# A change to a kernel

A Trainium2 kernel in raw Bass. Each change is traced through the code before it is run; then its result is given, and at the end why.

## The inputs

From the reference program:

~~~python
D_MODEL = 1024
BATCH = 1
SEQ = 512
DEPTH = 2
N_EVEN = (DEPTH + 1) // 2
N_ODD = DEPTH // 2
HGRN_HEADS = 4
HGRN_DK = 128
HGRN_DV = 128
HGRN_QK_WIDTH = HGRN_HEADS * HGRN_DK
HGRN_V_WIDTH = HGRN_HEADS * HGRN_DV
HGRN_CHUNK = 32
S5_WIDTH = D_MODEL // 2
S5_GROUP = 16
S5_GROUPS = S5_WIDTH // S5_GROUP
S5_STATE = 64
EVEN_PROJ = 2 * HGRN_QK_WIDTH + 2 * HGRN_V_WIDTH + S5_WIDTH
EVEN_MIX = HGRN_V_WIDTH + S5_WIDTH
GDN_HEADS = 8
GDN_DK = 128
GDN_DV = 128
GDN_QK = GDN_HEADS * GDN_DK
GDN_V = GDN_HEADS * GDN_DV
GDN_CONV = 4
GDN_CHUNK = 64
ODD_PROJ = 2 * GDN_QK + 2 * GDN_V + 2 * GDN_HEADS
PEER_HEADS = 8
PEER_NKEYS = 128
PEER_EXPERTS = PEER_NKEYS * PEER_NKEYS
PEER_DKEY = 256
PEER_DHALF = PEER_DKEY // 2
PEER_TOPK = 16
PEER_BLOCK = 128
RMS_EPS = 1e-6
L2_EPS = 1e-6
kernel_name = 'hybrid_hgrn2_s5_gdn_peer'
~~~

The reference program's inputs, by name, type and shape:

~~~text
x: float32 [1, 512, 1024]
norm_mix_w: float32 [2, 1024]
norm_ffn_w: float32 [2, 1024]
norm_out_w: float32 [1024]
ev_in_w: float32 [1, 1024, 2560]
ev_out_w: float32 [1, 1024, 1024]
hgrn_lb: float32 [2, 512]
hgrn_gn_w: float32 [1, 128]
s5_a_re: float32 [1, 32, 64]
s5_a_im: float32 [1, 32, 64]
s5_log_dt: float32 [1, 32]
s5_b_re: float32 [1, 32, 64, 16]
s5_b_im: float32 [1, 32, 64, 16]
s5_c_re: float32 [1, 32, 16, 64]
s5_c_im: float32 [1, 32, 16, 64]
s5_d: float32 [1, 32, 16]
s5_glu_w: float32 [1, 512, 512]
od_in_w: float32 [1, 1024, 4112]
od_out_w: float32 [1, 1024, 1024]
gdn_conv_w: float32 [1, 4, 3072]
gdn_a_log: float32 [1, 8]
gdn_dt_bias: float32 [1, 8]
gdn_gn_w: float32 [1, 128]
peer_wq: float32 [2, 1024, 2048]
peer_sub_keys: float32 [2, 2, 128, 128]
peer_u: float32 [2, 16384, 1024]
peer_v: float32 [2, 16384, 1024]
~~~

## The kernel

This version passes the check below. Parts that the changes do not touch are left out, as marked.

~~~python
import math
from contextlib import ExitStack
import concourse.bass as bass
from concourse import mybir
F32 = mybir.dt.float32
I32 = mybir.dt.int32
U32 = mybir.dt.uint32
ALU = mybir.AluOpType
ACT = mybir.ActivationFunctionType
AX = mybir.AxisListType
P = 128
D = 1024
T = 512
DC = D // P
TT = T // P
HG = 4
HC = 32
NCH = T // HC
ST = 16
GH = 8
PH = 8
NK = 128
TOPK = 16
E = NK * NK
EPS = 1e-6
HGRN_SCALE = 128 ** -0.5
GDN_SCALE = 128 ** -0.5
TWO_PI_HI = 6.28125
TWO_PI_LO = 6.283185307179586 - 6.28125
ROUND = 12582912.0
LOWEST = -3.0e38
ROOT_SET = "natural_log_exp_and_others"
NS = 8
NS_LONG = 15
PAIRS = 4
HEADS = PH * TT
GT = 2 * P
ROUNDS = 2 * HEADS
ROUTE_SLOT = 9
NSLOT = 4
SMALL = [("norm_w", 5 * DC), ("s5_are", ST), ("s5_aim", ST), ("s5_ldt", ST), ("s5_d", 4),
         ("lb", 8), ("gn", 2), ("conv", 96), ("ab", 16), ("ba_w", DC * 16), ("keys", 4 * NK)]
SMALL_AT = {}
_at = 0
for _n, _w in SMALL:
    SMALL_AT[_n] = (_at, _w)
    _at += _w
NSMALL = _at
ARENA = 42888
class Chain:
    def __init__(self, eng, sem):
        self.eng, self.sem, self.base, self.k = eng, sem, 0, 0
    def link(self, ins):
        self.k += 1
        ins.then_inc(self.sem, 1)
        self.eng.wait_ge(self.sem, self.base + self.k)
QUERY_AT = {1: (226, 242, 265, 270, 201, 210, 219, 235), 2: (482, 498, 521, 526, 472, 477, 487, 492)}
def query_at(gi, q):
    if gi in QUERY_AT:
        return QUERY_AT[gi][q]
    r = (-2, 14, 30, 46)[gi] + q
    return 16 * r + (8 if r == 0 else 9 if r % 8 == 0 and r > 0 else 2)
QUERIES = sorted(((gi, q) for gi in range(4) for q in range(PH)), key=lambda x: query_at(*x))
QUERY_N = {x: n for n, x in enumerate(QUERIES)}
def kept_apart(gi, q):
    return gi in QUERY_AT and q >= 4
def head_in_at(g, hd):
    return 13 + 25 * hd if g else (-167, -152, -119, -107)[hd]
def head_at(g, hd):
    return head_in_at(1, hd) + 5 if g else (-139, -132, -112, -100)[hd]
def state_at(g, st):
    return 6 + 7 * st if g else 4 * st - 134
def proj_at(g, x):
    if x[0] != "u":
        return head_in_at(g, x[0]) + 3 * x[1]
    return 1 + 3 * x[1] if g else (-170, -155, -128, -123)[x[1]]
PROJ = [("u", i) for i in range(4)] + [(hd, j) for hd in range(HG) for j in range(4)]
PROJ_N = {(g, x): 20 * g + n for g in range(2) for n, x in enumerate(sorted(PROJ, key=lambda x: proj_at(g, x)))}
def mixed_at(g):
    return state_at(g, ST) + 2
def first_at(m):
    return (264, 524)[m]
def spread(part):
    raw, at, by = SPREAD[part]
    return lambda t: at + (t - raw) * by
SPREAD = {"even": (1, 8, 1.05), 0: (264, 264, 1.0), 1: (524, 524, 1.03)}
def back_at(m, p):
    return first_at(m) + 32 + 6 * m + 34 * p
def front_at(m, p):
    return back_at(m, p - 1) + 7 if p else first_at(m) + 11 + 6 * m
def z_at(m, c):
    if m == 0:
        return back_at(0, 3) + (14 + 1.5 * c if c < 3 else 35 + 1.5 * (c - 3))
    return first_at(1) + 11 + (2 * c if c < 4 else 10 + 2.5 * (c - 4))
def z_banks(m):
    return (0, 1, 2, 3) if m else (0, 1, 0, 1)
def gated(n):
    return n if n <= 4 else n + 4
def front_step(p):
    return 3 if p else 2.5
def out_at(gi):
    return (0, 126, z_at(0, DC) + 2, back_at(1, 3) + 34)[gi]
LONG_FROM = 46 * TOPK
def slot_of(at):
    return at % NS if at < LONG_FROM else (at - LONG_FROM) % NS_LONG
SLOT_BEFORE, SLOT_USE = {}, {}
_uses = {}
for _i in range(ROUNDS * TOPK):
    _held = _uses.setdefault(slot_of(_i), [])
    SLOT_BEFORE[_i] = _held[-1] if _held else None
    SLOT_USE[_i] = len(_held) + 1
    _held.append(_i)
def block_of(k):
    return 2 * (k // 8) + k % 2
def rows_at(t, i):
    return TOPK * PH * t + (-7, -5.5, -4, -2.5, 0.5, 2, 3.5, 5)[i]
def finish_at(t, i):
    late = {0: 28, 2: 7, 4: 12}.get(t, 0)
    return TOPK * (PH * t + 8) + (6, 7, 8.5)[i] + late
def out_step(gi):
    return (0, 2.5, 1.5, 1.5)[gi]
def out_slot(gi):
    return spread(("even", 0, 1)[gi - 1])
def g_slot(g):
    return spread("even") if g else None
def weight_order():
    todo = []
    for g in range(2):
        for x in PROJ:
            at = x[1] if x[0] == "u" else (8, 4, 12, 16)[x[1]] + x[0]
            todo.append((spread("even")(proj_at(g, x)) if g else proj_at(g, x), 1, "e_mm", PROJ_N[g, x], at))
    for gi in range(4):
        for q in range(PH):
            for c in range(2):
                todo.append((query_at(gi, q) + 1.5 * c, 0, "q_mm", QUERY_N[gi, q] * 2 + c,
                             (28, 84)[gi // 2] + 2 * q + c))
        if gi:
            for c in range(8):
                todo.append((out_slot(gi)(out_at(gi) + out_step(gi) * c), 1, "o_mm", 8 * (gi - 1) + c, (20, 76)[gi // 2] + c))
    for m in range(2):
        for p in range(4):
            for i in range(6):
                todo.append((spread(m)(front_at(m, p) + front_step(p) * i), 1, "m_mm", (4 * m + p) * 6 + i,
                             44 + 8 * (i // 2) + 2 * p + i % 2))
    todo.sort()
    return todo
WROUND = [int(x[0] // TOPK) for x in weight_order()]
WEIGHTS = [x[2:] for x in weight_order()]
WSLOT = {(x[0], x[1]): n for n, x in enumerate(WEIGHTS)}
def side_order():
    todo = [(-10, "q", 0, -1), (-9, "sc", 0, -1), (-8, "q", 0, -2), (-7, "sc", 0, -2), (4.5, "q", 0, 0), (6.7, "sc", 0, 0)]
    for gi in range(4):
        for q in range(PH):
            if gi or q > 1:
                todo += [(query_at(gi, q) + 1.5, "q", gi, q), (query_at(gi, q) + 4.5, "sc", gi, q)]
    for t in range(1, 2 * TT):
        todo += [(rows_at(t, i), "x", t, i) for i in range(8)]
    for t in range(2 * TT):
        todo += [(finish_at(t, i), "hy", t, i) for i in range(3)]
    todo.sort()
    return [x[1:] for x in todo]
SIDE = {x: n for n, x in enumerate(side_order())}
SIDE_MM = {}
_n = 0
for _x in SIDE:
    _n += _x[0] != "q"
    SIDE_MM[_x] = _n
def states_before(n):
    return 2 * min(n, 4) + max(n - 4, 0)
class Paced:
    def __init__(self, start, steps, slot=None):
        self.start, self.steps, self.slot = start, steps, slot or (lambda t: t)
        self.due = self.slot(start)
    def upto(self, now):
        while self.due <= now:
            step = next(self.steps, None)
            self.due = math.inf if step is None else self.slot(self.start + step)
def trunk(nc, xT, wall, glu_w, s5_b, s5_bt, s5_c, small, uv_tab, out):
    ctx = ExitStack()
    with ctx:
        def sb(name, shape, dt=F32):
            return ctx.enter_context(nc.sbuf_tensor(name, shape, dt))
        def sem(name):
            return ctx.enter_context(nc.semaphore(name))
        h = sb("h", [P, DC, T])
        wring = sb("wring", [P, NSLOT, DC, P])
        scr = sb("scr", [P, 4, T])
        consts = sb("consts", [P, NSMALL])
        ident = sb("ident", [P, P])
        mean_d = sb("mean_d", [P, P])
        mean_h = sb("mean_h", [P, P])
        ones = sb("ones", [P, P])
        maskc = sb("maskc", [P, P])
        mask32 = sb("mask32", [P, P])
        iota16 = sb("iota16", [P, TOPK])
        cols = sb("cols", [P, 640])
        rt = sb("rt", [P, T])
        sel = sb("sel", [P, 164])
        arena = sb("arena", [P, ARENA])
        xps = [ctx.enter_context(nc.psum_tensor(f"xps{i}", [P, 2, T], F32)) for i in range(2)]
        ps = [xps[i // 2][:, i % 2, :] for i in range(4)]
        ps += [ctx.enter_context(nc.psum_tensor(f"ps{i}", [P, T], F32)) for i in range(4, 8)]
        def region(at, *shape):
            n = 1
            for x in shape:
                n *= x
            assert at + n <= ARENA, (at, n)
            v = arena[:, at:at + n]
            if len(shape) == 2:
                return v.rearrange("p (a b) -> p a b", a=shape[0])
            if len(shape) == 3:
                return v.rearrange("p (a b c) -> p a b c", a=shape[0], b=shape[1])
            return v
        def small_in(name):
            a, w = SMALL_AT[name]
            return consts[:, a:a + w]
        norm_w = small_in("norm_w").rearrange("p (n k) -> p n k", k=DC)
        conv_w = small_in("conv").rearrange("p (c j) -> p c j", j=4)
        ba_w = small_in("ba_w").rearrange("p (k m) -> p k m", m=16)
        keys = small_in("keys").rearrange("p (l c k) -> p l c k", l=2, c=2)
        gn_col = small_in("gn")
        eps_col = cols[:, 0:1]
        tab_c, tab_s = region(28160, ST, P), region(30208, ST, P)
        bw, baw = region(32256, 2, 4, P), region(33280, 2, 4, P)
        uT = region(34304, 4, GT)
        mixh = region(35328, HG, GT)
        turn_x, turn_y, turn_b = (region(36352 + GT * i, GT) for i in range(3))
        sg = region(36352, 4, GT)
        cw = region(37640, 4, ST, 32)
        k0 = region(39688, 4, P)
        m32 = region(42632, GT)
        lanes0 = region(15872, 8 * 258)
        bT, abT = region(18432, 2, 4, P), region(19456, 2, 4, P)
        tab_t = region(20480, 2, ST * 64)
        prod = [region(22528 + T * i, ST, 32) for i in range(4)]
        bmask = region(24576, P)
        glu_w2 = [region(13824, 4, T), region(26112, 4, T)]
        hstate = scr[:, 3, :].rearrange("p (a b) -> p a b", a=HG)
        halves = scr[:, :, :].rearrange("p a (b t) -> p (a b) t", b=2)
        halves1 = region(0, DC, GT)
        first_w = [region(9728 + 1024 * c if c < 4 else 17920 + 1024 * c, DC, P) for c in range(DC)]
        first_sq2 = [region(40200 + 1024 * t, DC, P) for t in range(2)]
        turn_pair = cols[:, 480:512].rearrange("p (s w) -> p s w", w=2)
        turn_back = cols[:, 512:544].rearrange("p (s w) -> p s w", w=2)
        x_last = cols[:, 544:576].rearrange("p (s w) -> p s w", w=2)
        z_first, z_tmp = cols[:, 12:14], cols[:, 14:16]
        totH = cols[:, 576:608].rearrange("p (h c) -> p h c", h=HG)
        lbv, oml, noml = cols[:, 48:52], cols[:, 52:56], cols[:, 56:60]
        def head_buf(g, hd, i, n=GT):
            at = (40200 if g else 2432 * hd) + GT * i
            return arena[:, at:at + n]
        def head_q(g, hd):
            return head_buf(g, hd, 0)
        def head_cum(g, hd):
            return head_buf(g, hd, 1)
        def head_att(g, hd):
            return head_buf(g, hd, 2)
        def head_key(g, hd):
            return head_buf(g, hd, 4)
        def head_ke(g, hd):
            return head_buf(g, hd, 5)
        def head_kd(g, hd):
            return head_buf(g, hd, 6)
        def head_v(g, hd):
            return head_buf(g, hd, 7)
        def head_gate(g, hd):
            return head_buf(g, hd, 3)
        def head_tok(g, hd):
            return head_buf(g, hd, 4, 2 * GT).rearrange("p (x t d) -> p x t d", x=2, t=2)
        def head_state(g, hd, c):
            return head_buf(g, hd, 6, 7 * P)[:, P * c - P:P * c] if c else hstate[:, hd, :]
        def head_banks(g, hd):
            return (ps[4], ps[5]) if g == 0 and hd % 2 else (ps[0], ps[1])
        def u_bank(g, i):
            return ps[i % 2 if g else 6][:, 0:GT]
        def drive_bank(g, st):
            return ps[2 if g or st % 2 == 0 else 7][:, 0:GT]
        def lane(g, st):
            at = 258 * (st % 2) + 37120 if g else 258 * (st % 8) + 15872
            return arena[:, at:at + 258].rearrange("p (w t) -> p w t", w=2)
        def by_pairs(q):
            return uT[:, q, :].rearrange("p (t e) -> p e t", e=2)
        sc = region(0, PH + 2, 2 * NK)
        xrep = region(2560, 4, D)
        ycur = region(6656, D)
        ysq = ycur.rearrange("p (k t) -> p k t", k=DC)
        xn = region(7680, DC, GT)
        scr_all = scr[:, :, :].rearrange("p a t -> p (a t)")
        pq = scr_all[:, GT:3 * GT].rearrange("p (c t) -> p c t", c=2)
        ring = region(9728, NS, 2 * D)
        ring_more = region(28160, NS_LONG - NS, 2 * D)
        def pair_row(at, part):
            n = slot_of(at)
            row = ring[:, n, :] if n < NS else ring_more[:, n - NS, :]
            return row[:, D * part:D * part + D]
        def whole_row(at):
            n = slot_of(at)
            return ring[:, n, :] if n < NS else ring_more[:, n - NS, :]
        hm = region(26112, DC, GT)
        raw = [region(28160 + 520 * i, 520) for i in range(3)]
        conv = [region(29720 + T * i, T) for i in range(3)]
        kbT, qdT, vb, invT, negA, inv, lmT, xs, kbe, ktail = (region(31256 + T * i, T) for i in range(10))
        zT = region(36376, GH, GT)
# ... lines 304 to 325 left out
        def raw_in(i):
            return raw[i][:, 0:518].rearrange("p (e t) -> p e t", e=2)
        def heads2(x):
            return x.rearrange("p (e t) -> p e t", e=2)
        def tiles4(x):
            return x.rearrange("p (j x) -> p j x", j=4)
        def tl(j):
            return slice(P * j, P * j + P)
        def own_tokens(gi):
            return slice(GT * (gi % 2), GT * (gi % 2) + GT)
        def rcol(i, n, dt=F32):
            return cols[:, i:i + n].bitcast(dt) if dt is not F32 else cols[:, i:i + n]
# ... lines 338 to 348 left out
        def score_rows(t, q):
            if t % 2 == 0 and kept_apart(t // 2, q):
                return sc_apart[:, q - 4, :]
            return sc[:, 2 + q if t % 2 else q % 2, :]
        def in_blocks(x):
            return x.unsqueeze(1).unsqueeze(3).to_broadcast([P, 2, TOPK, 2])
# ... lines 355 to 377 left out
        def s5t(i, w):
            return tab_t[:, i, 0:ST * w].rearrange("p (a b) -> p a b", a=ST)
# ... lines 380 to 383 left out
            def load(n):
                if n >= NSLOT:
                    before = WEIGHTS[n - NSLOT]
                    sp.wait_ge(s[before[0]], before[1] + 1)
                sp.dma_start(wring[:, n % NSLOT, :, :], wall[WEIGHTS[n][2]]).then_inc(w_arrived[n % NSLOT], 16)
# ... lines 389 to 404 left out
            def store(t):
                sp.wait_ge(s["tile_normed"], t - 1)
                sp.dma_start(out[:, :, P * (t - TT):P * (t - TT) + P], ysq).then_inc(s["out_stored"], 16)
            def load_z(chunks):
                for c in chunks:
                    sp.dma_start(z_w[c], wall[68 + c]).then_inc(s["z_loaded"], 16)
# ... lines 411 to 437 left out
        def _(pool):
# ... lines 439 to 455 left out
            def gather(g, k):
                at = g * TOPK + k
                if k == 0:
                    pool.wait_ge(s["ids_ready"], g + 1)
                    if g == 0:
                        pool.wait_ge(s["first_mm"], 4)
                if at == LONG_FROM:
                    pool.wait_ge(s["xn_ready"], 4)
                if SLOT_BEFORE[at] is not None:
# ... lines 465 to 479 left out
        def _(pe):
            def norm_sum(g):
                for k in range(DC):
                    if k % 4 == 0:
                        pe.wait_ge(s["sq_ready"], 2 * g + k // 4 + 1)
                    mm = pe.matmul(ps[(2, 6)[g]][:, 0:GT], mean_d[:, :], (halves, halves1)[g][:, k, :], start=(k == 0),
                                   stop=(k == DC - 1))
                mm.then_inc(s["sum_ready"], 1)
            pe.wait_ge(s["const_pool"], 1)
            norm_sum(0)
            def second_norm():
                pe.wait_ge(s["u_ready"], 4)
                norm_sum(1)
                yield 0
            def weights(stream, count, half, o, rhs, first=True):
                n = WSLOT[stream, count]
                if half == 0:
                    pe.wait_ge(w_arrived[n % NSLOT], 16 * (n // NSLOT + 1))
                for k in range(4 * half, 4 * half + 4):
                    mm = pe.matmul(o, wring[:, n % NSLOT, k, :], rhs[k], start=(first and k == 0),
                                   stop=(k == DC - 1), skip_group_check=True)
                if half:
                    mm.then_inc(s[stream], 1)
            side = ps[7]
            def side_free(key):
                if SIDE[key]:
                    pe.wait_ge(s["side_done"], SIDE[key])
            def query(gi, q, c):
                if c == 0:
                    side_free(("q", gi, q))
                    pe.wait_ge(s["xn_ready"], gi + 1)
                for half in range(2):
                    weights("q_mm", QUERY_N[gi, q] * 2 + c, half, side[:, GT * c:GT * c + GT],
                            [xn[:, k, :] for k in range(DC)])
            def scores(gi, q):
                side_free(("sc", gi, q))
                for j in range(4):
                    mm = pe.matmul(side[:, tl(j)], pq[:, j % 2, tl(j // 2)], keys[:, gi // 2, j % 2, :],
                                   start=(j == 0), stop=(j == 3), skip_group_check=True)
                mm.then_inc(s["side_mm"], 1)
            def first_tile_rows(i):
                pe.wait_ge(s["xn_first"], 1)
                if i >= 2:
                    pe.wait_ge(s["rows_done"], i - 1)
                for k in range(4):
                    for e in range(4):
                        mm = pe.matmul(ps[i % 2][32 * e:32 * e + 32, tl(k)], xn[:, 4 * (i % 2) + k, 32 * (i // 2):32 * (i // 2) + 32],
                                       ident[:, :], start=True, stop=True, skip_group_check=True)
                mm.then_inc(s["rows_mm"], 1)
            def to_rows(t, i):
                side_free(("x", t, i))
                pe.wait_ge(s["xn_ready"], t // 2 + 1)
                at = P * (t % 2) + 32 * (i // 2)
                for k in range(4):
                    for e in range(4):
                        mm = pe.matmul(side[32 * e:32 * e + 32, tl(k)], xn[:, 4 * (i % 2) + k, at:at + 32], ident[:, :],
                                       start=True, stop=True, skip_group_check=True)
                mm.then_inc(s["side_mm"], 1)
            def across(g):
                pe.wait_ge(s["ids_found"], g + 1)
                if g:
                    pe.wait_ge(s["ids_ready"], g)
                    pe.wait_ge(s["gate_found"], g)
                for e in range(4):
                    mm = pe.matmul(ps[6][32 * e:32 * e + 32, 0:2 * TOPK], place,
                                   mine[:, :, 4 * e:4 * e + 4, :].rearrange("p x n j -> p x (n j)"), start=True,
                                   stop=True, skip_group_check=True)
                mm.then_inc(s["ids_mm"], 1)
# ... lines 548 to 562 left out
                def residual(i, o):
                    for k in range(4 * i, 4 * i + 4):
                        pe.matmul(o[:, tl(k % 4)], ident[:, :], h[:, k, tl(t % TT)], start=(k % 4 == 0), stop=False,
                                  skip_group_check=True)
# ... lines 567 to 583 left out
            def proj(g, x, half, o):
                weights("e_mm", PROJ_N[g, x], half, o, [hm[:, k, :] for k in range(DC)])
# ... lines 586 to 616 left out
                def drive(st):
                    q, jj, n = st // 4, st % 4, ST * g + st
                    r = slice(32 * jj, 32 * jj + 32)
                    if jj == 0:
                        pe.wait_ge(s["u_ready"], 4 * g + q + 1)
                    pe.wait_ge(s["s5_xy"], n)
                    o = drive_bank(g, st)
                    for i in range(2):
                        for e, w in enumerate((baw, bw)):
                            mm = pe.matmul(o[:, tl(i)], w[r, i, q, :], by_pairs(q)[r, e, :], start=(e == 0),
                                           stop=(e == 1), skip_group_check=True)
                    mm.then_inc(s["s5_bu"], 1)
# ... lines 629 to 731 left out
            def first_rows(t, half, chunks):
                banks = ((ps[0], ps[1]), (ps[2], ps[4]))[t]
                for c in chunks:
                    if half == 0:
                        pe.wait_ge(s["first_w"], 16 * (4 if c < 4 else DC))
                    for k in range(4 * half, 4 * half + 4):
                        mm = pe.matmul(banks[c // 4][:, tl(c % 4)], first_w[c][:, k, :], mix[0][k][:, tl(t)],
                                       start=(c % 4 == 0 and k == 0), stop=(k == DC - 1), skip_group_check=True)
                    if half and c % 4 == 3:
                        mm.then_inc(s["first_mm"], 1)
            def first_sum(t):
                for k in range(DC):
                    if k % 4 == 0:
                        pe.wait_ge(s["hsq_ready"], 2 * t + k // 4 + 1)
                    mm = pe.matmul(ps[(3, 5)[t]][:, 0:P], mean_d[:, :], first_sq2[t][:, k, :], start=(k == 0),
                                   stop=(k == DC - 1))
                mm.then_inc(s["hsum"], 1)
            def first_query(hd):
                side_free(("q", 0, -1 - hd))
                pe.wait_ge(s["xn_first"], 1)
                for c in range(2):
                    n = WSLOT["q_mm", 2 * hd + c]
                    pe.wait_ge(w_arrived[n % NSLOT], 16 * (n // NSLOT + 1))
                    for k in range(DC):
                        mm = pe.matmul(side[:, GT * c:GT * c + P], wring[:, n % NSLOT, k, :], xn[:, k, tl(0)],
                                       start=(k == 0), stop=(k == DC - 1), skip_group_check=True)
                mm.then_inc(s["q_first"], 1)
            def first_scores(hd):
                side_free(("sc", 0, -1 - hd))
                for j in range(2):
                    mm = pe.matmul(side[:, tl(j)], pq[:, j, 0:P], keys[:, 0, j, :], start=(j == 0), stop=(j == 1),
                                   skip_group_check=True)
                mm.then_inc(s["side_mm"], 1)
# ... lines 765 to 782 left out
            def first_glu():
                def part(ks, n):
                    o = ps[(6, 5)[n // 2]][:, GT * (n % 2):GT * (n % 2) + GT]
                    for k in ks:
                        mm = pe.matmul(o, glu_w2[0][:, k, P * n:P * n + P], uT[:, k, :], start=(n % 2 + k == 0),
                                       stop=(k == 3), skip_group_check=True)
                    return mm
# ... lines 790 to 792 left out
                for n in (0, 1):
                    part(range(3), n)
                yield 1.5
                pe.wait_ge(s["hg_root"], 4)
                for n in (2, 3):
                    part(range(3), n)
                yield 5
                pe.wait_ge(s["mixh_ready"], 4)
# ... lines 801 to 803 left out
                for n in range(4):
                    mm = part((3,), n)
                    if n % 2:
                        mm.then_inc(s["s5_glu"], 1)
            def glu(g):
                pe.wait_ge(s["s5_gelu"], 3)
                pe.wait_ge(s["glu_loaded"], 32)
                for n in range(4):
                    o = ps[2 + n // 2][:, GT * (n % 2):GT * (n % 2) + GT]
                    for k in range(4):
                        mm = pe.matmul(o, glu_w2[1][:, k, P * n:P * n + P], uT[:, k, :], start=(k == 0), stop=(k == 3),
                                       skip_group_check=True)
                    if n % 2:
                        mm.then_inc(s["s5_glu"], 1)
                        if n == 1:
                            yield 1
# ... lines 820 to 835 left out
            def front(m, p):
                n, step = 4 * m + p, front_step(p)
                for i in range(6):
# ... lines 839 to 854 left out
                    if i in (3, 5):
                        e = i // 2 - 1
                        yield step * (2 * e + 2) + 4.5
                        pe.wait_ge(s["l2_sq"], 2 * n + e + 1)
                        pe.matmul(ps[e][:, :], ones[:, :], raw[e][:, 0:T], start=True,
                                  stop=True).then_inc(s["l2_sum"], 1)
            def z_in(m):
# ... lines 862 to 1034 left out
            paced += [Paced(-80, first_glu()), Paced(mixed_at(1) + 1, glu(1), g_slot(1)), Paced(3.25, two_heads())]
            paced += [Paced(first_at(m), gates_in(m), spread(m)) for m in range(2)]
            paced += [Paced(z_at(m, 0), z_in(m), spread(m)) for m in range(2)]
            paced += [Paced(back_at(m, p), back(m, p), spread(m)) for m in range(2) for p in range(4)]
            paced += [Paced(front_at(m, p), front(m, p), spread(m)) for m in range(2) for p in range(4)]
            paced += [Paced(out_at(gi), out_rows(gi), out_slot(gi)) for gi in range(1, 4)]
            for x in range(-360, 0):
                for part in paced:
                    part.upto(x / 2)
            pe.wait_ge(s["s5_xy"], ST)
            first_rows(1, 0, range(3))
# ... lines 1046 to 1065 left out
            for r in range(ROUNDS + 1):
                for x in range(2 * TOPK):
# ... lines 1068 to 1070 left out
                    if r < ROUNDS and k > 1 and k % 2 == 1:
                        values(r, int(k) // 2 - 1)
                    now = TOPK * r + k
                    for c in range(2):
                        if now - 1.5 * c in queries:
                            query(*queries[now - 1.5 * c], c)
                    if now - 4.5 in queries:
                        scores(*queries[now - 4.5])
                    if now in rows:
                        to_rows(*rows[now])
                    if now in finishes:
                        finish(*finishes[now])
                    if k == 6.5 and r + 1 < ROUNDS:
                        across(r + 1)
                    for part in paced:
                        part.upto(TOPK * r + k)
        @block.scalar
        def _(act):
            own = Chain(act, s["act_own"])
            def squares(g):
                act.wait_ge(x_loaded[g], 16)
                for i in range(2):
                    act.activation((halves, halves1)[g][:, 4 * i:4 * i + 4, :], h[:, 4 * i:4 * i + 4, own_tokens(g)],
                                   ACT.Square).then_inc(s["sq_ready"], 1)
            def norm_root(g):
                act.preload_act_table_set(ROOT_SET)
                act.wait_ge(s["sum_ready"], g + 1)
                root = (trt, nrt)[g]
                own.link(act.activation(root, ps[(2, 6)[g]][:, 0:GT], ACT.Ln, bias=eps_col))
                act.activation(root, root, ACT.Exp, scale=-0.5).then_inc(s["root_ready"], 1)
            def second_norm():
                act.wait_ge(s["mixh_ready"], 1)
                squares(1)
                yield 12
                norm_root(1)
# ... lines 1106 to 1118 left out
            def mark(ins):
                own.k += 1
                ins.then_inc(own.sem, 1)
            def settled():
                act.wait_ge(own.sem, own.base + own.k)
            def query(gi, q):
                act.wait_ge(s["q_mm"], QUERY_N[gi, q] * 2 + 2)
                act.activation(pq, side[:, :].rearrange("p (c t) -> p c t", c=2), ACT.Copy).then_inc(s["side_done"], 1)
            def scores(gi, q):
                act.wait_ge(s["side_mm"], SIDE_MM["sc", gi, q])
                if kept_apart(gi, q):
                    act.wait_ge(s["ids_ready"], 2 * PH * gi - PH + q + 1)
                elif q > 1:
                    act.wait_ge(s["ids_ready"], 2 * PH * gi + q - 1)
                elif gi:
                    act.wait_ge(s["ids_ready"], 2 * PH * (gi - 1) + PH + q + 1)
                for t in range(2):
                    m = act.activation(score_rows(2 * gi + t, q), side[:, GT * t:GT * t + GT], ACT.Copy)
                m.then_inc(s["side_done"], 1)
            def first_tile_rows(i):
                act.wait_ge(s["rows_mm"], i + 1)
                act.activation(xrep[:, i // 2, T * (i % 2):T * (i % 2) + T], ps[i % 2][:, :],
                               ACT.Copy).then_inc(s["rows_done"], 1)
            def to_rows(t, i):
                act.wait_ge(s["side_mm"], SIDE_MM["x", t, i])
                act.wait_ge(s["dot_done"], PH * TOPK * t - TOPK + 8 * (i // 4) + 7 + i // 2 % 2)
                act.activation(xrep[:, i // 2, T * (i % 2):T * (i % 2) + T], side[:, :],
                               ACT.Copy).then_inc(s["side_done"], 1)
            def soft(g):
                act.wait_ge(s["soft_in"], g + 1)
                act.activation(soft_e, sel_v, ACT.Exp, bias=soft_m, accum_out=soft_s).then_inc(s["soft_exp"], 1)
# ... lines 1150 to 1164 left out
            def y_rows(t):
                act.wait_ge(s["v_free"], (t + 1) * PH * TOPK)
                if t > TT:
                    act.wait_ge(s["out_stored"], 16 * (t - TT))
                for i in range(2):
                    m = act.activation(ycur[:, T * i:T * i + T], ps[4 + i][:, :], ACT.Copy)
                m.then_inc(s["y_copied"], 1)
# ... lines 1172 to 1185 left out
            def decay_rate():
                act.activation(na, small_in("ab")[:, 0:GH], ACT.Exp).then_inc(s["s5_trig_exp"], 1)
            def u_rows(g):
                for i in range(4):
                    yield proj_at(g, ("u", i)) - proj_at(g, ("u", 0)) + 3
                    act.wait_ge(s["e_mm"], PROJ_N[g, ("u", i)] + 1)
                    act.activation(uT[:, i, :], u_bank(g, i), ACT.Copy).then_inc(s["u_ready"], 1)
            def pair_weights():
                for i in range(2):
                    act.wait_ge(s["ab_tr"], i + 1)
                    act.activation(baw[:, i], ps[(2, 7)[i]][:, :].rearrange("p (q t) -> p q t", q=4),
                                   ACT.Copy).then_inc(s["baw_ready"], 1)
                yield 0
# ... lines 1199 to 1245 left out
            def first_glu():
                act.wait_ge(s["s5_ysum"], 3)
                act.activation(uT[:, 0:3, :], uT[:, 0:3, :], ACT.Gelu).then_inc(s["s5_gelu"], 1)
                yield 12.5
                act.wait_ge(s["s5_ysum"], 4)
                act.activation(uT[:, 3, :], uT[:, 3, :], ACT.Gelu).then_inc(s["s5_gelu"], 1)
                for i in range(2):
                    yield 14 + i
                    act.wait_ge(s["s5_glu"], i + 1)
                    act.activation(sg[:, 2 * i:2 * i + 2, :], heads2(ps[(6, 5)[i]][:, :]),
                                   ACT.Sigmoid).then_inc(s["s5_sig"], 1)
            def first_norm(t):
                for i in range(2):
                    act.wait_ge(s["out_added"], 2 * t + i + 1)
                    act.activation(first_sq2[t][:, 4 * i:4 * i + 4, :], h[:, 4 * i:4 * i + 4, tl(t)],
                                   ACT.Square).then_inc(s["hsq_ready"], 1)
                act.preload_act_table_set(ROOT_SET)
                act.wait_ge(s["hsum"], t + 1)
                act.wait_ge(s["hm_ready"], 4)
                own.link(act.activation(nrt[:, tl(t)], ps[(3, 5)[t]][:, 0:P], ACT.Ln, bias=eps_col))
                act.activation(nrt[:, tl(t)], nrt[:, tl(t)], ACT.Exp, scale=-0.5).then_inc(s["h_root"], 1)
            def first_query(hd):
                act.wait_ge(s["q_first"], hd + 1)
                act.activation(pq[:, :, 0:P], side[:, :].rearrange("p (c t) -> p c t", c=2)[:, :, 0:P],
                               ACT.Copy).then_inc(s["side_done"], 1)
            def first_scores(hd):
                act.wait_ge(s["side_mm"], SIDE_MM["sc", 0, -1 - hd])
                act.activation(sc[:, hd, :], side[:, 0:GT], ACT.Copy).then_inc(s["side_done"], 1)
            def two_heads():
                act.wait_ge(s["q_mm"], 4)
                act.activation(pq, side[:, :].rearrange("p (c t) -> p c t", c=2), ACT.Copy).then_inc(s["side_done"], 1)
                yield 1.5
                act.wait_ge(s["side_mm"], SIDE_MM["sc", 0, 0])
                act.activation(sc[:, 2:4, :], side[:, :].rearrange("p (g k) -> p g k", g=2),
                               ACT.Copy).then_inc(s["side_done"], 1)
            def glu(g):
                act.wait_ge(s["s5_ysum"], 8)
                act.activation(uT, uT, ACT.Gelu).then_inc(s["s5_gelu"], 1)
                for i in range(2):
                    yield 2.5 + i
                    act.wait_ge(s["s5_glu"], 2 * g + i + 1)
                    act.activation(sg[:, 2 * i:2 * i + 2, :], heads2(ps[2 + i][:, :]),
                                   ACT.Sigmoid).then_inc(s["s5_sig"], 1)
# ... lines 1289 to 1306 left out
            def front(m, p):
                n, step = 4 * m + p, front_step(p)
                for i in range(3):
# ... lines 1310 to 1331 left out
                    own.link(act.activation(conv[i], conv[i], ACT.Silu))
                    act.activation(raw[i][:, 0:T], conv[i], ACT.Square).then_inc(s["l2_sq"], 1)
                    yield step * (2 * i + 2) + 5
                    act.preload_act_table_set(ROOT_SET)
                    act.wait_ge(s["l2_sum"], 2 * n + i + 1)
                    own.link(act.activation(raw[i][:, 0:T], ps[i][:, :], ACT.Ln, bias=eps_col))
                    act.activation(raw[i][:, 0:T], raw[i][:, 0:T], ACT.Exp, scale=-0.5).then_inc(s["l2_root"], 1)
            def z_in(m):
                for i in range(4):
                    yield z_at(m, 2 * i + 1) - z_at(m, 0) + 1.5
                    act.wait_ge(s["z_mm"], 8 * m + 2 * i + 2)
                    if m:
                        act.wait_ge(s["o_mm"], 16)
                        dst = zT[:, 2 * i:2 * i + 2, :]
                    else:
                        if i >= 2:
                            act.wait_ge(s["mix1_ready"], 4 + i - 1)
                        dst = heads2(z_gate[i % 2])
                    act.activation(dst, heads2(ps[z_banks(m)[i]][:, :]), ACT.Silu).then_inc(s["z_done"], 1)
# ... lines 1351 to 1417 left out
            def out_rows(gi):
                z = out_step(gi)
                for i in range(4):
                    yield 2 * z * i + z + 3
                    act.wait_ge(s["out_added"], 4 * gi + i + 1)
                    act.activation(heads2(hsq[gi - 1][i]), h[:, 2 * i:2 * i + 2, own_tokens(gi)],
                                   ACT.Square).then_inc(s["hsq_ready"], 1)
                yield 8 * z + 5.5
                act.preload_act_table_set(ROOT_SET)
                act.wait_ge(s["hsum"], gi + 2)
                own.link(act.activation(nrt, ps[2][:, 0:GT], ACT.Ln, bias=eps_col))
                act.activation(nrt, nrt, ACT.Exp, scale=-0.5).then_inc(s["h_root"], 1)
# ... lines 1430 to 1433 left out
            paced += [Paced(-81.5, first_glu()), Paced(mixed_at(1), glu(1), g_slot(1)), Paced(5.25, two_heads())]
            paced += [Paced(first_at(m), gates_in(m), spread(m)) for m in range(2)]
            paced += [Paced(z_at(m, 0), z_in(m), spread(m)) for m in range(2)]
            paced += [Paced(back_at(m, p), back(m, p), spread(m)) for m in range(2) for p in range(4)]
            paced += [Paced(front_at(m, p), front(m, p), spread(m)) for m in range(2) for p in range(4)]
            paced += [Paced(out_at(gi), out_rows(gi), out_slot(gi)) for gi in range(1, 4)]
            for x in range(-360, 0):
                for part in paced:
                    part.upto(x / 2)
            first_norm(0)
            first_query(0)
# ... lines 1445 to 1456 left out
            for r in range(ROUNDS + 1):
                done = r // PH - 1 if r % PH == 0 and r else None
                for x in range(2 * TOPK):
# ... lines 1460 to 1466 left out
                    if k == (5 if r % PH == 1 else 3) and r + 1 < ROUNDS:
                        soft(r + 1)
                    now = TOPK * r + k
                    if now - 3.5 in queries:
                        query(*queries[now - 3.5])
                    if now - 5 in queries:
                        scores(*queries[now - 5])
                    if now - 0.5 in rows:
                        to_rows(*rows[now - 0.5])
                    if now - 0.5 in finishes:
                        finish(*finishes[now - 0.5])
                    if r == 14 and k == 2:
                        decay_rate()
                    for part in paced:
                        part.upto(TOPK * r + k)
        @block.vector
        def _(dve):
# ... lines 1484 to 1501 left out
            def norm_apply(n, root, src, dst, ks):
                for k in ks:
                    m = stt(dst[:, k, :], src[:, k, :], norm_w[:, n, k:k + 1], root, ALU.mult, ALU.mult)
                return m
# ... lines 1506 to 1542 left out
            def mixer_in(g):
                dve.wait_ge(s["root_ready"], g + 1)
                if g:
                    dve.wait_ge(s["e_mm"], 20)
                for i in range(2):
                    norm_apply(0, (trt, nrt)[g], h[:, :, own_tokens(g)], hm,
                               range(4 * i, 4 * i + 4)).then_inc(s["hm_ready"], 1)
# ... lines 1550 to 1586 left out
            def spread32(x):
                return x.unsqueeze(2).to_broadcast([P, ST, 32])
            def times(re, im, x_re, x_im):
                for n, (x, y) in enumerate(((re, x_re), (im, x_im), (re, x_im), (im, x_re))):
                    mm = tt(prod[n], x, spread32(y), ALU.mult)
                link(mm)
# ... lines 1593 to 1627 left out
                def total(q):
                    dve.wait_ge(s["s5_y"], ST * g + 4 * q + 4)
                    stt(by_pairs(q), by_pairs(q), small_in("s5_d")[:, q:q + 1], heads2(ps[3][:, 0:GT]), ALU.mult,
                        ALU.add).then_inc(s["s5_ysum"], 1)
# ... lines 1632 to 1727 left out
            def glu(g):
                yield 4
                for i in range(2):
                    dve.wait_ge(s["s5_sig"], 2 * g + (2 if g else i + 1))
                    x = uT[:, 2 * i:2 * i + 2, :]
                    mm = tt(x, x, sg[:, 2 * i:2 * i + 2, :], ALU.mult)
                    if i or g == 0:
                        mm.then_inc(s["mixu_ready"], 1)
                if g == 0:
                    mixer_in(1)
            def first_added(t):
                banks = ((ps[0], ps[1]), (ps[2], ps[4]))[t]
                for i in range(2):
                    dve.wait_ge(s["first_mm"], 2 * t + i + 1)
                    x = h[:, 4 * i:4 * i + 4, tl(t)]
                    tt(x, x, tiles4(banks[i][:, :]), ALU.add).then_inc(s["out_added"], 1)
            def first_apply(t):
                dve.wait_ge(s["h_root"], t + 1)
                dve.wait_ge(s["out_added"], 2 * t + 2)
                norm_apply(1, nrt[:, tl(t)], h[:, :, tl(t)], xn[:, :, tl(t)],
                           range(DC)).then_inc(s[("xn_first", "xn_ready")[t]], 1)
            def mark(ins):
                own.k += 1
                ins.then_inc(own.sem, 1)
            def settled():
                dve.wait_ge(own.sem, own.base + own.k)
# ... lines 1754 to 1830 left out
            def across(g):
                dve.wait_ge(s["ids_mm"], g + 1)
                ts(ids[g % 2], ps[6][:, 0:TOPK], float(g // HEADS * E), None, ALU.add).then_inc(s["ids_ready"], 1)
                dve.tensor_copy(gate[g % 2], ps[6][:, TOPK:2 * TOPK]).then_inc(s["gate_found"], 1)
            def dot(g, k):
                at = g * TOPK + k
                if g == 0 and k % 8 < 2:
                    dve.wait_ge(s["rows_done"], 2 * block_of(k) + 2)
                elif g % PH == 0 and k % 8 < 2:
                    dve.wait_ge(s["side_done"], SIDE["x", g // PH, 2 * block_of(k) + 1] + 1)
                dve.wait_ge(arrived[slot_of(at)], 16 * SLOT_USE[at])
                u = pair_row(at, 0)
                dve.tensor_tensor_reduce(u, u, xrep[:, block_of(k), :], 1.0, 0.0, ALU.mult, ALU.add,
                                         dots[g % 2][:, k:k + 1]).then_inc(s["dot_done"], 1)
# ... lines 1845 to 1908 left out
            def front(m, p):
                n, step = 4 * m + p, front_step(p)
                for i in range(3):
# ... lines 1912 to 1924 left out
                    if i < 2:
                        yield step * (2 * i + 2) + 6
                        dve.wait_ge(s["l2_root"], 2 * n + i + 1)
                        stt(conv[i], raw[i][:, 0:T], (GDN_SCALE, 1.0)[i], conv[i], ALU.mult,
                            ALU.mult).then_inc(s["l2_done"], 1)
            def update(dst, mask, src):
                return dve.copy_predicated(tiles4(dst), mask.bitcast(U32).unsqueeze(1).to_broadcast([P, 4, P]),
                                           tiles4(src))
# ... lines 1933 to 1980 left out
            def z_in(m):
                for i in range(4):
                    yield max(z_at(0, 2 * i + 1) + 2, back_at(0, 3) + 33.5) - z_at(0, 0)
                    dve.wait_ge(s["z_done"], i + 1)
                    dve.wait_ge(s["mix1_ready"], 4 + i)
                    z = zT[:, 2 * i:2 * i + 2, :]
                    tt(z, z, heads2(z_gate[i % 2]), ALU.mult).then_inc(s["mix1_ready"], 1)
# ... lines 1988 to 2007 left out
            paced += [Paced(finish_at(t, 2) - 8.5, tile_done(t)) for t in (1, 3, 4, 5, 6)]
            paced += [Paced(first_at(m), gates_in(m), spread(m)) for m in range(2)]
            paced += [Paced(z_at(m, 0), z_in(m), spread(m)) for m in range(1)]
            paced += [Paced(back_at(m, p), back(m, p), spread(m)) for m in range(2) for p in range(4)]
            paced += [Paced(front_at(m, p), front(m, p), spread(m)) for m in range(2) for p in range(4)]
            paced += [Paced(out_at(gi), out_rows(gi), out_slot(gi)) for gi in range(1, 4)]
            for x in range(-360, 0):
                for part in paced:
                    part.upto(x / 2)
            first_added(0)
            first_apply(0)
# ... lines 2019 to 2025 left out
            for r in range(ROUNDS + 1):
                for k in range(TOPK):
                    if r < ROUNDS:
                        dot(r, k)
                    if r == 0 and k == 1:
                        first_apply(1)
                    for part in paced:
                        part.upto(TOPK * r + k)
                    if k == 5:
                        for _ in nxt:
# ... lines 2036 to 2041 left out
                    if r + 1 < ROUNDS and k == 7:
                        across(r + 1)
                    for part in paced:
                        part.upto(TOPK * r + k + 0.5)
            for _ in tile_done(2 * TT - 1):
                pass
def host_layout(i):
    import numpy as np
    f = {k: np.asarray(v) for k, v in i.items()}
    def chunks(w):
        k, n = w.shape
        return w.reshape(k // P, P, n // P, P).transpose(2, 1, 0, 3)
    def rows(w, c):
        return np.moveaxis(w.reshape((c, P) + w.shape[1:]), 0, 1)
# ... lines 2056 to 2070 left out
    ab = np.tile(np.concatenate([f["gdn_a_log"][0], f["gdn_dt_bias"][0]]), (P, 1))
# ... lines 2072 to 2090 left out
def kernel(**inputs):
# ... lines 2092 to 2096 left out
    args = [nc.dram_tensor(n, a.shape, mybir.dt.from_np(a.dtype), kind="ExternalInput").ap()
            for n, a in arrays.items()]
    out = nc.dram_tensor("out", (P, DC, T), F32, kind="ExternalOutput").ap()
# ... lines 2100 to 2104 left out
~~~

## The check

Each version is built for the chip and then run in the instruction-level simulator with its race detector on. The run must end, and the outputs must be finite and agree with the reference within bounds. A version can fail by a data race, a semaphore race, a deadlock, NaN or inf, wrong values, a read of memory that it has not written, or a refusal by the build. The simulator fills memory that was never written with NaN and refuses most reads of bytes that still belong to an earlier tile. The race detector takes semaphore waits and drains, with what follows from them, as order. Queue order serves between TensorE's matmuls and transposes, except in the row-tile case below; on another engine it does not order a compute instruction's write after an earlier compute instruction's read, whatever the distance. It also counts as data races, when nothing orders them, two engines on one PSUM bank and 32-partition quadrant, reads included; two matmuls from different row tiles of one tiling mode into one bank and quadrant; and two Pool instructions in which different Q7 cores both read or both write the same 16 partitions, the cores being counted from each operand's start partition. A wait on an engine's compute instruction covers its earlier compute instructions. Most reads of SBUF or PSUM bytes last written under another tensor's name are refused, padding included.

## Change 1, to the kernel above

~~~diff
--- before.py
+++ after.py
@@ -54,7 +54,7 @@
         self.k += 1
         ins.then_inc(self.sem, 1)
         self.eng.wait_ge(self.sem, self.base + self.k)
-QUERY_AT = {1: (226, 242, 265, 270, 201, 210, 219, 235), 2: (482, 498, 521, 526, 472, 477, 487, 492)}
+QUERY_AT = {1: (226, 242, 265, 270, 201, 210, 219, 235), 2: (482, 498, 521, 526, 487, 492, 503, 514)}
 def query_at(gi, q):
     if gi in QUERY_AT:
         return QUERY_AT[gi][q]
~~~

### Trace

1. The diff has one hunk. It alters `QUERY_AT[2]`, places q = 4..7: 472, 477, 487, 492 become 487, 492, 503, 514. This moves `query`/`scores` of those heads on PE and Activation. It reorders `QUERIES`, `QUERY_N`, `WEIGHTS`, `SIDE` and `SIDE_MM`. Touched are bank `ps[7]` (`side`), `pq`, `sc`, `sc_apart`, `wring`, and semaphores `side_done`, `side_mm`, `q_mm`, `w_arrived`.

2. New order of the gi = 2 queries: 482 (q0), 487 (q4), 492 (q5), 498 (q1), 503 (q6), 514 (q7), 521 (q2), 526 (q3). The smallest gap is 5. The code issues PE `query` c = 0 at +0, c = 1 at +1.5, Activation `query` at +3.5, PE `scores` at +4.5, Activation `scores` at +5. With a gap of 5 the next query's `side_free` comes after the previous `scores` on PE, so the gap alone is legal.

3. Does the weight ring keep one order? `weight_order` sorts on the same `query_at`, and `QUERY_N` follows it. For gi = 2, `o_mm` starts at `z_at(0, 8) + 2` = 398 + 35 + 7.5 + 2 = 442.5 and ends near 453. The fronts of m = 1 start at 541. Between them only queries use the ring, so load order and PE order agree in this window.

4. Does a later score overwrite rows still needed? For kept-apart heads `act.wait_ge(s["ids_ready"], 2 * PH * gi - PH + q + 1)` gives 29..32 for q = 4..7. `across(r + 1)` on VectorE brings `ids_ready` to 32 at about 16·30 + 7 = 487. Activation's score copies now come at 492, 497, 508 and 519, so those waits can be met. The readers are in `route`, which is left out; rounds 36..39 lie well after 519.

5. Does another user of `side` fall within the moved windows? `rows_at(4, i)` = 512 + (-7, -5.5, -4, -2.5, 0.5, 2, 3.5, 5) = 505, 506.5, 508, 509.5, 512.5, 514, 515.5, 517. The old gi = 2 list had nothing between 498 and 521, and the last use by 498 ends at 503. The new 503 and 514 fall among these transposes.

6. `side_order` around 503: ("sc", 2, 1) at 502.5, ("q", 2, 6) at 504.5, ("x", 4, 0) at 505, ("x", 4, 1) at 506.5, ("sc", 2, 6) at 507.5. Call the index of ("sc", 2, 1) B; the next ones are B+1, B+2, B+3, B+4.

7. PE: `query(2, 6, 0)` at 503 waits `side_done` ≥ B+1, met by Activation's `scores(2, 1)` at 503. Its c = 1 half goes at 504.5. At 505 `to_rows(4, 0)` runs `side_free(("x", t, i))`, which waits `side_done` ≥ B+2. The increment that takes the count from B+1 to B+2 is the one in Activation's `query(2, 6)`.

8. Activation: `if now - 0.5 in rows` puts `to_rows(4, 0)` at 505.5, while `if now - 3.5 in queries` puts `query(2, 6)` at 506.5. So `act.wait_ge(s["side_mm"], SIDE_MM["x", t, i])` stands before the copy of q6. That `side_mm` count needs PE's `to_rows(4, 0)` matmuls. Could some other increment serve? In PE order the only later `side_mm` increments come after the blocked `side_free`, and the printed `side_done` increments are all on Activation's queue, now stopped. The definition of `rows` is in omitted lines; its use together with `SIDE["x", ...]` implies `rows_at`.

9. The result is a cycle: PE waits for Activation's `query(2, 6)`, which is behind an Activation wait for PE's next matmuls. Both queues issue in order and wait before issue, so no timing opens it.

10. The 514 place has its own cycle. ("q", 2, 7) sorts at 515.5, after ("x", 4, 5) at 514. At now = 514 PE calls `query` before `to_rows`, so `side_free(("q", 2, 7))` waits for the copy of a transpose that PE issues only afterwards. It would come later than the first cycle.

11. Weighing: the ring, `ids_ready` waits and 5-unit gaps hold; the `side` hand-over does not. The cycle at 505 is certain on every schedule and comes before the one at 514. No wrong data can be read first, since each engine stops at its wait. Forecast: PE and Activation block each other around round 31, and the run does not end.

Verdict before the run: it deadlocks (chance of passing: 3 in 100).

### Result

The version deadlocked.

~~~text
DeadlockException: Deadlock detected!
simulate(): machine quiescent with 5 timeline(s) still parked — deadlock:
  Core 0: ACT waits for PE, PE waits for ACT.
  Core 0: ACT is stuck at I-16147 (EventSemaphore, just before kernel.py:1145): side_mm (Sem164) is 54 and must be >= 55. PE I-9712 (Matmult, kernel.py:535) would add 1, but comes 16 instructions after I-9696, where PE is stuck; 58 more instructions would add to it.
  Core 0: PE is stuck at I-9696 (EventSemaphore, just before kernel.py:535): side_done (Sem165) is 75 and must be >= 76. ACT I-16148 (Activation, kernel.py:1145) would add 1, but comes 1 instruction after I-16147, where ACT is stuck; 70 more instructions would add to it.
  Core 0: DVE is stuck at I-23313 (EventSemaphore, just before kernel.py:1843): side_done (Sem165) is 75 and must be >= 78. ACT I-16148 (Activation, kernel.py:1145) would add 1, but comes 1 instruction after I-16147, where ACT is stuck; 70 more instructions would add to it.
  Core 0: PL is stuck at I-2538 (RegisterMove, just before kernel.py:466): v_free (Sem174) is 504 and must be >= 506. PE I-9734 (Matmult, kernel.py:556) would add 1, but comes 36 instructions after I-9696, where PE is stuck; 519 more instructions would add to it.
  Core 0: SP is stuck at I-333 (DMACopy, kernel.py:388): q_mm (Sem161) is 42 and must be >= 43. PE I-9820 (Matmult, kernel.py:499) would add 1, but comes 113 instructions after I-9696, where PE is stuck; 21 more instructions would add to it.
~~~

## Trying a fix

Steps 6 to 10 found it: PE's `to_rows` lacks `side_done` 76, Activation's needs `side_mm` 55. Both `side` cycles need 503 and 514 gone. Gaps of 5 ending by 500 put four apart heads later than originally if q0 and q1 move to 475 and 500.

~~~diff
--- before.py
+++ after.py
@@ -55,5 +55,5 @@
         ins.then_inc(self.sem, 1)
         self.eng.wait_ge(self.sem, self.base + self.k)
-QUERY_AT = {1: (226, 242, 265, 270, 201, 210, 219, 235), 2: (482, 498, 521, 526, 487, 492, 503, 514)}
+QUERY_AT = {1: (226, 242, 265, 270, 201, 210, 219, 235), 2: (475, 500, 521, 526, 480, 485, 490, 495)}
 def query_at(gi, q):
     if gi in QUERY_AT:
~~~

The last score before the transposes is issued at 504.5 on PE and copied at 505, ahead of the transpose at 505 and its copy at 505.5, so both cycles close. Heads 4 to 7 still run later than 472, 477, 487 and 492, and `ids_ready` 32 comes near 487, before the copy at 500. The new risk is head 1's copy moving from 503 to 505: left-out `route` code may want it earlier, though other heads are copied as late in a round. Chance of passing: 84 in 100.

The patched version passed the check.

The run confirms that 475 to 500 in steps of 5 clears both cycles, and that head 1's copy at 505 comes early enough for the left-out `route`, which the forecast had left open; no chip ran it. The patch cures the fault. It gives up the change's exact places: the four apart heads land at 480 to 495, later than before the change but earlier than it asked, and untouched heads 0 and 1 move too. Of the delays of 15, 15, 16 and 22 that the change asked for, 8, 8, 3 and 3 remain.

## Why change 1 failed

The deciding rule comes from the code: `SIDE`'s order must be the order in which both PE and Activation issue, yet a query is copied 3.5 after its start and a transpose 0.5 after. Before the change no gi = 2 query lay between 498 and 521, so the transposes kept `side` to themselves.

A chip would hang too. The two queues wait on each other by semaphore, and the Trainium skill's page on hangs names unsatisfiable waits as a cause.

The trace in hindsight. Steps 6 to 8 decided it, with B = 74. Step 3, "The fronts of m = 1 start at 541", is slightly off: 541 is the raw `front_at(1, 0)`, and `spread(1)` makes it about 541.5, which alters nothing there. One phrase of step 5 is false, "The new 503 and 514 fall among these transposes": the transposes run from 505 to 517, so 503 precedes them; its use of `side`, 503 to 508, overlaps. The result settles step 8's doubt about the left-out definition of `rows`, since Activation did stop at the transpose's wait. Step 4's statement on `route` rested on left-out lines. Step 10's second cycle at 514 follows from the printed code, with the left-out `queries` and `rows` read as their use implies, but was never reached; the patched version has no query at 503 or 514.

To carry over. When a query's slot moves among other users of one shared PSUM bank, list each engine's issue times for the hand-over and check that both follow the order in which the counts in `SIDE` were sorted.
